# A change to a kernel

A Trainium2 kernel in Tile. Each change is traced through the code before it is run; then its result is given, and at the end why.

## The inputs

From the reference program:

~~~python
D_MODEL = 1024
BATCH = 1
SEQ = 256
DEPTH = 2
D_MLSTM = D_MODEL
N_MLSTM_HEADS = 4
MLSTM_HEAD_DIM = D_MLSTM // N_MLSTM_HEADS
D_CONV = D_MODEL
N_CONV_GROUPS = 8
D_MIX = D_MLSTM + D_CONV
D_IN_PROJ = 2 * D_MLSTM + 2 * D_CONV
MLSTM_CONV_K = 4
CONFORMER_CONV_K = 31
CHUNK = 128
D_FF = 4 * D_MODEL
N_ADA = 6
EPS = 1e-6
DEPTH_2 = 1
MEM_LEN = 256
RMS_EPS = 1e-6
NEG_INF = -1e30
FORCE = 1e6
POOL_WINDOWS = (2, 4, 8, 16)
POOL_GROUPS = len(POOL_WINDOWS)
POOL_GROUP_DIM = D_MODEL // 8
POOL_WIDTH = POOL_GROUPS * POOL_GROUP_DIM
NSA_HEADS = 16
NSA_KV_HEADS = 4
NSA_GROUP = NSA_HEADS // NSA_KV_HEADS
HEAD_DIM = 64
NSA_WIDTH = NSA_HEADS * HEAD_DIM
KV_WIDTH = NSA_KV_HEADS * HEAD_DIM
CMP_LEN = 32
CMP_STRIDE = 16
SEL_BLOCK = 64
N_SELECT = 16
WINDOW = 512
NSA_Q_BLOCK = 64
X_HEADS = 4
X_HEAD_DIM = 128
X_WIDTH = X_HEADS * X_HEAD_DIM
N_BUCKETS = 32
MAX_DISTANCE = 128
PEER_HEADS = 8
N_KEYS = 128
N_EXPERTS = N_KEYS * N_KEYS
PEER_QDIM = 256
PEER_HALF = PEER_QDIM // 2
def setup_inputs(seed=0):
    out = dict(first_inputs(seed))
    for name, value in second_inputs(seed + 1).items():
        if name != "x":
            out[name + "_2"] = value
    return out
def setup_inputs(seed=0):
    import zlib
    import numpy as np
    out = dict(_drawn_inputs(seed))
    spreads = {}
    factors = {'b_conv_m': 5.224,
     'g_mh': 3.716,
     'b_dw': 3.966,
     'g_cn': 2.967,
     'b_cn': 8.0,
     'pe_k_2': 64.0,
     'g_mem_2': 8.0,
     'g_ffn_2': 5.874,
     'rel_bias_2': 3.061,
     'pool_scale_2': 3.895}
    for name, (base, spread) in spreads.items():
        noise = np.random.default_rng([zlib.crc32(name.encode()), seed]).standard_normal(out[name].shape)
        drawn = base * np.exp(spread * noise) if base else spread * noise
        out[name] = __import__('jax').numpy.asarray(drawn.astype(out[name].dtype))
    for name, factor in factors.items():
        out[name] = (out[name] * factor).astype(out[name].dtype)
    return out
~~~

## The kernel

This version passes the check below. Parts that the changes do not touch are left out, as marked.

~~~python
import math
from contextlib import ExitStack
import concourse.bass as bass
import concourse.tile as tile
from concourse import mybir
from concourse._compat import with_exitstack
F32 = mybir.dt.float32
F32R = mybir.dt.float32r
U32 = mybir.dt.uint32
AF = mybir.ActivationFunctionType
OP = mybir.AluOpType
PSUM = bass.MemoryType.PSUM
P = 128
T = 256
D = 1024
KC = 8
# ... lines 17 to 36 left out
class Stream:
    RAW, HI, LO = 4, 4, 3
    def __init__(self, nc, pool):
        self.nc, self.pool = nc, pool
        self.units = []
        self.n_dma = self.n_hi = self.n_lo = self.n_use = 0
        self.raw, self.hi, self.lo = {}, {}, {}
        self.sub = nc.vector
    def add(self, ap):
        self.units.append(ap)
    def pump(self):
        nc, n = self.nc, len(self.units)
        while True:
            moved = False
            while self.n_dma < n and self.n_dma < self.n_lo + self.RAW:
                t = self.pool.tile([P, KC, P], F32, name="wraw", tag="wraw", bufs=self.RAW)
# ... lines 53 to 57 left out
            if i < self.n_dma and i < self.n_use + self.HI:
                self.hi[i] = self.pool.tile([P, KC, P], F32R, name="whi", tag="whi", bufs=self.HI)
# ... lines 60 to 63 left out
            if i < self.n_hi and i < self.n_use + self.LO:
                self.lo[i] = self.pool.tile([P, KC, P], F32R, name="wlo", tag="wlo", bufs=self.LO)
# ... lines 66 to 71 left out
    def next(self):
        self.pump()
        i = self.n_use
        assert i < self.n_lo
        self.n_use += 1
        return self.hi.pop(i), self.lo.pop(i)
@with_exitstack
def build(ctx: ExitStack, tc: tile.TileContext, A, out, stop=None):
# ... lines 80 to 82 left out
    wp = ctx.enter_context(tc.tile_pool(name="wp", bufs=1))
# ... lines 84 to 86 left out
    dram = ctx.enter_context(tc.tile_pool(name="dram", bufs=1, space=bass.MemoryType.DRAM))
    b1_stack = ExitStack()
    b1 = b1_stack.enter_context(tc.tile_pool(name="b1", bufs=1))
    def big(name, shape=(P, KC, T), dt=F32):
        return act.tile(list(shape), dt, name=name, tag="act")
    def small(name, n=T, bufs=2):
        return sm.tile([P, n], F32, name=name, tag=name, bufs=bufs)
    def mm_bank():
        return ps.tile([P, 512], F32, name="mm", tag="mm", bufs=2)
    def aux_bank():
        return ps.tile([P, 512], F32, name="aux", tag="aux", bufs=2)
    def acc_bank():
        return ps.tile([P, 512], F32, name="acc", tag="acc", bufs=4)
    mm = nc.tensor.matmul
    sc = nc.scalar
    ve = nc.vector
    cols = const.tile([P, NCOL], F32, name="cols")
    nc.sync.dma_start(cols, A["cols"])
    def col(name, l=None, i=0, n=1):
        o, w = COLS[(name, l)] if l is not None else COLS[name]
        return cols[:, o + i:o + i + n]
    x = const.tile([P, KC, T], F32, name="x")
    nc.sync.dma_start(x, A["xT"])
    cst = const.tile([P, NCONST], F32, name="cst")
    nc.sync.dma_start(cst, A["cst"])
    def cc(name, i=0, n=None):
        o, w = CONST[name]
        return cst[:, o + i:o + i + (n or w)]
    ident = cc("ident")
# ... lines 116 to 121 left out
    table = [None]
    def tab(name):
        if table[0] != name:
            sc.preload_act_table_set(name)
            table[0] = name
    LNEXP, SILU, EXP = "natural_log_exp_and_others", "silu_and_others", "exp_and_others"
    pending = []
    def flush():
        while pending:
            pending.pop(0)()
# ... lines 132 to 137 stand in the diff
            try:
                next(q[0])
                n -= 1
            except StopIteration:
                q.pop(0)
    def bg(n):
        step(bgq, n)
    def fill(n):
        step(fillq, n)
    def finish(g):
        for _ in g:
            pass
    ws = Stream(nc, wp)
    def three(o, hi, lo, rhs, start, stop):
        xh, xl = rhs
        mm(o, hi, xh, start=start, stop=False)
        mm(o, hi, xl, start=False, stop=False)
        mm(o, lo, xh, start=False, stop=stop)
    def unit(rhs, o, start, stop):
        flush()
# ... lines 158 to 169 stand in the diff
        mm(o[:, :T], ones[1], sq, start=k == 0, stop=k == KC - 1)
    def rstd_of(o):
        r = small("rs_r")
        tab(LNEXP)
        sc.activation(r, o[:, :T], AF.Ln, bias=eps, scale=1.0 / D)
        sc.activation(r, r, AF.Exp, scale=-0.5)
        return r
    def sumsq(src):
        o = aux_bank()
        for k in range(KC):
            q = small("sq", bufs=2)
            sc.activation(q, src[:, k, :], AF.Square)
            sum_acc(o, q, k)
        return o
    def modulated(src, o, scale, shift):
        r = rstd_of(o)
        hi, lo = big("h_h", dt=F32R), big("h_l", dt=F32R)
        for k in range(KC):
            t = small("ta", bufs=3)
            ve.tensor_tensor(out=t, in0=src[:, k, :], in1=r, op=OP.mult)
            h = small("tb", bufs=3)
            sc.activation(h, t, AF.Identity, bias=0.0 if shift is None else shift[:, k:k + 1],
                          scale=scale[:, k:k + 1])
            flush()
            split_chunk(h, hi[:, k, :], lo[:, k, :])
        fill(2)
        return pairs(hi, lo)
    def premod(l, g, isc):
        s = b1.tile([P, KC], F32, name="premod", tag="premod", bufs=2)
        ve.scalar_tensor_tensor(out=s, in0=mods[l][:, isc * 8:isc * 8 + 8], scalar=1.0, in1=col(g, l, n=8),
                                op0=OP.add, op1=OP.mult)
# ... lines 201 to 203 left out
        ve.tensor_tensor(out=s, in0=mods[l][:, igt * 8:igt * 8 + 8], in1=col(g, l, n=8), op=OP.mult)
# ... lines 205 to 224 left out
    tab(SILU)
    csil = const.tile([P, KC], F32, name="csil")
    sc.activation(csil, col("c", n=8), AF.Silu)
    crep = const.tile([P, KC, 32], F32, name="crep")
    ve.tensor_copy(crep, csil[:, :, None].to_broadcast([P, KC, 32]))
    mods = [const.tile([P, 48], F32, name=f"mod{l}") for l in range(L1)]
    def ada(l, third, bank, ahead, eng):
        wt = {}
        def load(kc):
            if kc < KC:
                wt[kc] = big("wada", (P, 4, 512))
                eng.dma_start(wt[kc], A["w_ada"][l, kc * P:(kc + 1) * P, third * 2048:(third + 1) * 2048])
        for kc in range(ahead):
            load(kc)
        yield
        o = bank()
        for kc in range(KC):
            w = wt.pop(kc)
            for g in range(4):
                mm(o[32 * g:32 * g + 32, :], crep[:, kc, :], w[:, g, :], start=kc == 0, stop=kc == KC - 1,
                   tile_position=(0, 32 * g))
            load(kc + ahead)
            yield
        row = b1.tile([P, 512], F32, name="wide", tag="wide", bufs=3)
        sc.copy(row, o)
        yield
        tr = bank()
        for b in range(4):
            nc.tensor.transpose(tr[:, b * P:(b + 1) * P], row[:, b * P:(b + 1) * P], ident)
        m = mods[l][:, third * 16:(third + 1) * 16]
        src = tr.rearrange("p (b g r) -> p g b r", b=4, g=4)[:, :, :, 0]
# ... lines 256 to 261 stand in the diff
        nc.gpsimd.dma_start(mt, A["memT"])
        o = sumsq(mt)
        r = rstd_of(o)
        hi, lo = big("mem_h", dt=F32R), big("mem_l", dt=F32R)
        for k in range(KC):
            t = small("tb", bufs=3)
            ve.scalar_tensor_tensor(out=t, in0=mt[:, k, :], scalar=col("g_mem_2", i=k), in1=r, op0=OP.mult, op1=OP.mult)
            split_chunk(t, hi[:, k, :], lo[:, k, :])
            flush()
        memo["h"] = pairs(hi, lo)
        memo["kv"] = big("mkv", (P, 2, 4, T))
    def memory_keys():
        for c in range(4):
            o = mm_bank()
            hi, lo = ws.next()
            for k in range(KC):
                three(o[:, :T], hi[:, k, :], lo[:, k, :], memo["h"][k], k == 0, k == KC - 1)
                if k % 2:
                    yield
            sc.copy(memo["kv"][:, 0, c, :], o[:, :T])
    def memory_values():
        outs = [mm_bank(), mm_bank()]
        for _ in token_major(memo["h"], outs, 4, 512):
            yield
        for s in range(2):
            sc.copy(memo["kv"][:, 1, 2 * s:2 * s + 2, :].rearrange("p a b -> p (a b)"), outs[s])
    def token_major(rhs, outs, n_units, n):
        per = 1024 // n
        for u in range(n_units):
            hi, lo = ws.next()
            h2 = hi.rearrange("p a b -> p (a b)")
            l2 = lo.rearrange("p a b -> p (a b)")
            for s in range(2):
                for i in range(per):
                    k = u * per + i
                    xh, xl = rhs[k][0][:, s * P:(s + 1) * P], rhs[k][1][:, s * P:(s + 1) * P]
                    wh, wl = h2[:, i * n:(i + 1) * n], l2[:, i * n:(i + 1) * n]
                    o = outs[s][:, 0:n]
                    mm(o, xh, wh, start=k == 0, stop=False)
                    mm(o, xh, wl, start=False, stop=False)
                    mm(o, xl, wh, start=False, stop=k == KC - 1)
                    if n == 512 or i % 2:
                        yield
# ... lines 305 to 323 left out
    def layer(l, xo):
# ... lines 325 to 358 left out
        def conv_norm(c2):
# ... lines 360 to 363 left out
            sq = b1.tile([P, 512], F32, name="wide", tag="wide", bufs=3)
# ... lines 365 to 367 left out
            s2 = b1.tile([P, 512], F32, name="wide", tag="wide", bufs=3)
# ... lines 369 to 373 left out
        for c in range(KC):
# ... lines 375 to 379 left out
            sg = small("sg")
# ... lines 381 to 436 left out
        for hp in range(2):
            hi, lo = ws.next()
# ... lines 439 to 478 left out
        for i in (4, 5, 2, 3, 0, 1):
            for g in range(4):
                n = i * 4 + g
                src = (q, kk, vT)[n // 8][:, n % 8, :]
                mm(go[32 * g:32 * g + 32, :T], wg[:, n, :], src, start=i == 4, stop=i == 1,
                   tile_position=(0, 32 * g))
        rows = big("rows")
# ... lines 486 to 488 left out
        gp = aux_bank()
# ... lines 490 to 495 left out
        sc.activation(ft, ft, AF.Exp, scale=-1.0)
        sc.activation(ft, ft, AF.Ln, bias=1.0)
# ... lines 498 to 509 left out
        for hd in range(4):
            scores(hd)
        ve.tensor_tensor(out=ft, in0=fg, in1=ft, op=OP.subtract)
        one_row = ones[1][:, 0:1].to_broadcast([P, T])
        ve.tensor_tensor_scan(bcum, one_row, ft, 0.0, op0=OP.mult, op1=OP.add)
        ve.tensor_tensor(out=rr, in0=ig, in1=bcum, op=OP.subtract)
# ... lines 516 to 519 left out
        ve.tensor_tensor_scan(mx, one_row, rr, 0.0, op0=OP.mult, op1=OP.max)
        negm = b1.tile([P, 512], F32, name="wide", tag="wide", bufs=3)[:, 0:384]
# ... lines 522 to 525 left out
        ve.tensor_tensor(out=emt, in0=bcum, in1=mx, op=OP.add)
# ... lines 527 to 533 left out
            w = b1.tile([P, 384], F32, name="mw", tag="mw", bufs=2)
# ... lines 535 to 542 left out
        sc.activation(emt, emt, AF.Exp, scale=-1.0)
        den = aux_bank()
        nsb = big("nsb")
        for hd in range(4):
# ... lines 547 to 558 left out
            mm(den[32 * hd:32 * hd + 32, 0:T], ones[1][:, 0:32], sw[:, 0:T], start=True, stop=False,
               tile_position=(0, 32 * hd))
            mm(den[32 * hd:32 * hd + 32, P:T], ones[1][:, 0:32], sw[:, T:], start=False, stop=True,
               tile_position=(0, 32 * hd))
            sq = b1.tile([P, 512], F32, name="wide", tag="wide", bufs=3)
# ... lines 564 to 569 left out
        dd, vv = rows[:, 0, :], rows[:, 1, :]
        sc.activation(dd, den[:, 0:T], AF.Abs)
        ve.tensor_tensor(out=dd, in0=dd, in1=emt, op=OP.max)
        ve.scalar_tensor_tensor(out=dd, in0=dd, scalar=EPS, in1=dd, op0=OP.mult, op1=OP.mult)
        ve.tensor_tensor(out=vv, in0=den[:, T:], in1=dd, op=OP.add)
        ve.tensor_scalar(vv, vv, 1e18, None, op0=OP.min)
        tab(LNEXP)
        sc.activation(vv, vv, AF.Ln)
        sc.activation(vv, vv, AF.Exp, scale=-0.5)
        bg(4)
        hmh, hml = big("hm_h", dt=F32R), big("hm_l", dt=F32R)
        for hd in range(4):
# ... lines 582 to 613 left out
        xo = residual(y, so)
# ... lines 615 to 621 left out
        def square(c, o, fh, fl):
            r = small("ta", bufs=3)
            sc.activation(r, o, AF.Relu)
            f = small("tb", bufs=3)
            sc.activation(f, r, AF.Square)
            split_chunk(f, fh[:, c, :], fl[:, c, :])
        for kg in range(4):
            fh, fl = big("f_h", dt=F32R), big("f_l", dt=F32R)
            for c in range(KC):
                if kg == 0 and c < 2:
                    if c == 0:
                        o2 = [mm_bank()[:, :T] for _ in range(2)]
                        unit_pair(h, o2)
                    square(c, o2[c], fh, fl)
                    continue
                o = mm_bank()
                unit(h, o[:, :T], True, True)
                square(c, o[:, :T], fh, fl)
            if kg == 3:
                y = big("y")
                so = aux_bank()
                if l == 0:
                    fillq.append(ada(1, 1, mm_bank, 4, nc.gpsimd))
                    fill(1)
                elif stop is None:
                    fillq.append(memory_values())
            for m in range(KC):
                unit(pairs(fh, fl), yo[m], kg == 0 and m % 2 == 0, kg == 3 and m % 2 == 1)
                if kg == 3 and m % 2:
# ... lines 651 to 656 stand in the diff
        for l in range(L1):
            xo = layer(l, xo)
            fill(1000)
            if stop == l:
                break
    else:
        xo = sumsq(x)
    b1_stack.close()
    if stop is not None and stop < 2:
        nc.sync.dma_start(out, x)
        return
    if stop is not None:
        memory_prep()
        finish(memory_keys())
# ... lines 671 to 687 stand in the diff
        tz = big("tz", (P, KC, T))
# ... lines 689 to 733 stand in the diff
                    r = slice(64 * hf, 64 * hf + 64)
# ... lines 735 to 786 stand in the diff
        for t in range(2):
            nc.tensor.transpose(tr[:, t * P:(t + 1) * P], s[:, t * P:(t + 1) * P], ident)
        p = wk.tile([P, 2, 4, 32], F32, name="pc", tag="pc", bufs=2)
        p3 = p.rearrange("p t r c -> p (t r) c")
        ve.tensor_tensor(out=p.rearrange("p t r c -> p t (r c)"), in0=tr[:, 0:T].rearrange("p (t n) -> p t n", t=2),
                         in1=tcm[:, :, 4 * g:4 * g + 4, :].rearrange("p t r c -> p t (r c)"), op=OP.add)
        m = wk.tile([P, 2, 4], F32, name="cm", tag="cm", bufs=2)
        m2 = m.rearrange("p t r -> p (t r)")
# ... lines 795 to 800 stand in the diff
        ve.tensor_tensor(out=p3, in0=p3, in1=m2[:, :, None].to_broadcast([P, 8, 32]), op=OP.mult)
        yield
        tr = aux_bank()
        for t in range(2):
# ... lines 805 to 811 stand in the diff
        ns = T if tch else P
        st = wk.tile([P, 2, 2, ns], F32, name="st", tag="st", bufs=2)
        for i in range(2):
            hd = g * 4 + rp * 2 + i
            o = acc_bank()
            rhs = kz[:, g, :].rearrange("p (b s) -> p b s", b=2)[:, :, 0:ns]
            mm(o[:, 0:2 * ns], q[:, gp * 4 + rp * 2 + i, tch * P:(tch + 1) * P], rhs, start=True, stop=True)
# ... lines 819 to 827 stand in the diff
        ve.tensor_reduce(m4, s4, axis=mybir.AxisListType.X, op=OP.max, negate=True)
        f = wk.tile([P, 2, 2], F32, name="sf4", tag="sf4", bufs=3)
# ... lines 830 to 835 stand in the diff
        for n in range(4):
            ve.tensor_scalar(s4[:, n, :], s4[:, n, :], f4[:, n:n + 1], None, op0=OP.mult)
    def att_transpose(u, st):
        g, tch, rp = u
        nb = 2 if tch else 1
        pt = wk.tile([P, 2 * nb, 2, P], F32, name="pt", tag="pt", bufs=2)
        for b2 in range(nb):
            tr = aux_bank()
            for j in range(2):
                br, sb = (b2, j) if nb == 2 else (j, 0)
                for i in range(2):
                    nc.tensor.transpose(tr[:, (j * 2 + i) * P:(j * 2 + i + 1) * P], st[:, i, br, sb * P:(sb + 1) * P],
# ... lines 848 to 853 stand in the diff
        gp, hf = g // 2, g % 2
        r = slice(64 * hf, 64 * hf + 64)
        o = aux_bank()
        for n in range(2 * nb):
            br, sb = (n // 2, n % 2) if nb == 2 else (n, 0)
            mm(o[r, 0:T], vt[:, br, sb, g * 64:(g + 1) * 64], pt[:, n].rearrange("p i t -> p (i t)"), start=n == 0,
               stop=False, tile_position=(0, 64 * hf))
        for i in range(2):
# ... lines 862 to 948 stand in the diff
        d = 1
        while d < w:
            b = small("pa", 16 + T, bufs=2)
            ve.tensor_tensor(out=b[:, d:], in0=a[:, d:], in1=a[:, 0:16 + T - d], op=OP.add)
            nc.gpsimd.memset(b[:, 0:d], 0.0)
            a = b
            d *= 2
        pl = small("ta", bufs=3)
        ve.scalar_tensor_tensor(out=pl, in0=a[:, 16:], scalar=1.0 / w, in1=up[:, 16:], op0=OP.mult,
# ... lines 958 to 984 stand in the diff
        def f(o, c):
            if c % 2 == 0:
                half[key] = ws.next()
# ... lines 988 to 1017 stand in the diff
    wk_stack.close()
    pp = ctx.enter_context(tc.tile_pool(name="pp", bufs=1))
    h = modulated(x, xo, col("g_ffn_2", n=8), None)
    sk = big("sk", (P, 16, P))
    nc.sync.dma_start(sk, A["sk"])
    iota = pp.tile([P, P], F32, name="iota")
    nc.gpsimd.iota(iota, pattern=[[1, P]], base=0, channel_multiplier=0, allow_small_or_imprecise_dtypes=True)
    sv = pp.tile([P, 2, 16, 16], F32, name="sv")
    iu = pp.tile([P, 2, 16, 16], U32, name="iu")
# ... lines 1027 to 1034 left out
    def keys(grp, t, bank):
        for i in range(4):
            hp = grp * 4 + i
            top16(bank[:, i * P:(i + 1) * P], sv[:, t, hp, :], iu[:, t, hp, :])
            yield
    def route(t):
        X = mybir.AxisListType.X
# ... lines 1042 to 1046 left out
        ve.tensor_tensor(out=cand, in0=s2[:, :, 0, :, None].to_broadcast([P, 8, 16, 16]),
# ... lines 1048 to 1051 left out
        for hd in range(8):
# ... lines 1053 to 1060 left out
        ve.tensor_tensor(out=best, in0=best, in1=top[:, :, None].to_broadcast([P, 8, 16]), op=OP.subtract)
        sc.activation(best, best, AF.Exp)
        sm8 = pp.tile([P, 8], F32, name="sm8", tag="sm8", bufs=1)
        ve.tensor_reduce(sm8, best, axis=X, op=OP.add)
        ve.reciprocal(sm8, sm8)
        ve.tensor_tensor(out=best, in0=best, in1=sm8[:, :, None].to_broadcast([P, 8, 16]), op=OP.mult)
# ... lines 1067 to 1080 left out
        tr = aux_bank()
# ... lines 1082 to 1114 left out
    gens = []
# ... lines 1116 to 1163 left out
        ve.tensor_tensor(out=g.rearrange("p (a b) -> p a b", a=16), in0=slot(j).rearrange("p (a b) -> p a b", a=16),
                         in1=w, op=OP.mult)
# ... lines 1166 to 1175 left out
    for j in range(P):
# ... lines 1177 to 1181 left out
        hi, lo = ws.next()
# ... lines 1183 to 1188 left out
    xo = aux_bank()
    for c in range(KC):
        ve.tensor_tensor(out=x[:, c, :], in0=x[:, c, :], in1=yo[c], op=OP.add)
        sq = small("sq", bufs=2)
# ... lines 1193 to 1196 left out
        ve.scalar_tensor_tensor(out=x[:, c, :], in0=x[:, c, :], scalar=col("g_final_2", i=c), in1=r, op0=OP.mult,
                                op1=OP.mult)
        if c % 2:
            nc.sync.dma_start(out[:, c - 1:c + 1, :], x[:, c - 1:c + 1, :])
def layout(inp):
# ... lines 1202 to 1237 left out
    def tiles(w):
        K, M = w.shape
        return w.reshape(K // P, P, M // P, P).transpose(2, 1, 0, 3)
    wA = np.empty((L1, 118, P, KC, P), np.float32)
    for l in range(L1):
# ... lines 1243 to 1248 left out
        for i, n in enumerate(("w_v", "w_q", "w_k")):
            a = f[n][l].reshape(2, 2, 2, P, 256).transpose(0, 3, 1, 2, 4)
            wA[l, 32 + 2 * i:34 + 2 * i] = a.reshape(2, P, KC, P)
        t = tiles(f["w_out"][l])
        wA[l, 38:46] = t[:, :, 0:8]
        wA[l, 46:54] = t[:, :, 8:16]
        t1 = tiles(f["w_ff1"][l])
        t2 = tiles(f["w_ff2"][l])
# ... lines 1257 to 1259 left out
    wg = np.zeros((L1, P, 24, 32), np.float32)
    for l in range(L1):
        a = f["w_gates"][l].reshape(3, 2, P, 4, 8)
        wg[l, :, :, :8] = a.transpose(2, 0, 3, 1, 4).reshape(P, 24, 8)
    w2 = f["w_in_2"][0]
    o_q, o_kv, o_g, o_x, o_m = 512, 1536, 3072, 3120, 3632
    def kvc(i):
        return w2[:, o_kv + 256 * i:o_kv + 256 * (i + 1)]
    def rows(w, n):
        return w.reshape(w.shape[0] * n // 1024 // P, 1024 // n, P, n).transpose(0, 2, 1, 3).reshape(-1, P, KC, P)
    def halves(w):
        t = tiles(w)
        return t.reshape(4, 2, P, 4, P).transpose(0, 2, 1, 3, 4).reshape(4, P, KC, P)
    qw = w2[:, o_q:o_q + 1024].reshape(1024, 2, 2, 4, 64).transpose(0, 1, 3, 2, 4).reshape(1024, 1024)
    nw = f["w_nsa_out_2"][0].reshape(2, 2, 4, 64, 1024).transpose(0, 2, 1, 3, 4).reshape(1024, 1024)
    gw = np.zeros((1024, P), np.float32)
    gw[:, :48] = w2[:, o_g:o_g + 48]
# ... lines 1277 to 1284 stand in the diff
            units.append(tm[br * 8 + c][None])
            if c % 2 == 0:
                units.append(y[c // 2][None])
    for c in range(8):
        units += [tm[8 + c][None], yn[c][None]]
    units += [tiles(f["w_o_2"][0]), tiles(f["w_peer_q_2"][0])]
    wB = np.concatenate(units)
    assert wB.shape[0] == N_B, wB.shape
    dist = np.arange(384) - 127
    n = np.maximum(dist, 0)
    large = 16 + (np.log(np.maximum(n, 1).astype(np.float32) / np.float32(16))
                  / np.float32(math.log(8.0)) * np.float32(16)).astype(np.int32)
# ... lines 1297 to 1308 stand in the diff
def kernel(**inputs):
    import numpy as np
    import concourse.bacc as bacc
    from concourse.bass_utils import run_bass_kernel_spmd
    arrays = layout(inputs)
    nc = bacc.Bacc("TRN2", target_bir_lowering=False, num_devices=1)
    aps = {n: nc.dram_tensor(n, a.shape, mybir.dt.from_np(a.dtype), kind="ExternalInput").ap()
           for n, a in arrays.items()}
    out = nc.dram_tensor("out", (P, KC, T), F32, kind="ExternalOutput").ap()
    with tile.TileContext(nc) as tc:
        build(tc, aps, out)
    r = run_bass_kernel_spmd(nc, [arrays], core_ids=[0])
    return np.ascontiguousarray(r.results[0]["out"].transpose(2, 1, 0).reshape(1, T, D))
~~~

## The check

Each version is built for the chip and then run in the instruction-level simulator with its race detector on. The run must end, and the outputs must be finite and agree with the reference within bounds. A version can fail by a data race, a semaphore race, a deadlock, NaN or inf, wrong values, a read of memory that it has not written, or a refusal by the build. The simulator fills memory that was never written with NaN and refuses most reads of bytes that still belong to an earlier tile. Tile gives a tile its slot at its first write; tiles of one tag take their slots in the order in which the code first writes them, while other ready work may be reordered; a deadlock over slots is found when the kernel is built. The race detector takes semaphore waits and drains, with what follows from them, as order. Queue order serves between TensorE's matmuls and transposes, except in the row-tile case below; on another engine it does not order a compute instruction's write after an earlier compute instruction's read, whatever the distance. It also counts as data races, when nothing orders them, two engines on one PSUM bank and 32-partition quadrant, reads included; two matmuls from different row tiles of one tiling mode into one bank and quadrant; and two Pool instructions in which different Q7 cores both read or both write the same 16 partitions, the cores being counted from each operand's start partition. A wait on an engine's compute instruction covers its earlier compute instructions. Most reads of SBUF or PSUM bytes last written under another tensor's name are refused, padding included.

## Change 1, to the kernel above

~~~diff
--- before.py
+++ after.py
@@ -132,6 +132,10 @@
     def split_chunk(src, hi, lo):
         sc.copy(hi, src)
         pending.append(lambda: ve.tensor_tensor(out=lo, in0=src, in1=hi.bitcast(F32), op=OP.subtract))
+    later = []
+    def run_later():
+        while later:
+            later.pop(0)()
     bgq, fillq = [], []
     def step(q, n):
         while n > 0 and q:
@@ -158,12 +162,16 @@
         hi, lo = ws.next()
         for k in range(KC):
             three(o, hi[:, k, :], lo[:, k, :], rhs[k], start and k == 0, stop and k == KC - 1)
+            if k == 3:
+                run_later()
     def unit_pair(rhs, outs):
         flush()
         w = [ws.next() for _ in outs]
         for k in range(KC):
             for o, (hi, lo) in zip(outs, w):
                 three(o, hi[:, k, :], lo[:, k, :], rhs[k], k == 0, k == KC - 1)
+            if k == 3:
+                run_later()
     def pairs(hi, lo):
         return [(hi[:, k, :], lo[:, k, :]) for k in range(KC)]
     def sum_acc(o, sq, k):
@@ -256,6 +264,18 @@
         ve.tensor_tensor(out=m.rearrange("p (g b) -> p g b", b=4), in0=src,
                          in1=col("b_ada", l, third * 16, 16).rearrange("p (g b) -> p g b", b=4), op=OP.add)
         yield
+    rvd = dram.tile([16, 384], F32, name="rvd")
+    def bias_rows():
+        relx = b1.tile([33, 16], F32, name="relx")
+        nc.gpsimd.memset(relx[32:33, :], -1e30)
+        nc.sync.dma_start(relx[0:32, :], A["rel"])
+        oh = b1.tile([P, 512], F32, name="wide", tag="wide", bufs=3)[0:33, 0:384]
+        nc.sync.dma_start(oh, A["buckets"])
+        o = aux_bank()
+        mm(o[0:16, 0:384], relx, oh, start=True, stop=True)
+        rv = b1.tile([P, 512], F32, name="wide", tag="wide", bufs=3)[0:16, 0:384]
+        ve.tensor_copy(rv, o[0:16, 0:384])
+        nc.gpsimd.dma_start(rvd, rv)
     memo = {}
     def memory_prep():
         mt = big("mem")
@@ -651,6 +671,7 @@
                     evict_y(yo[m - 1], y, m - 1, gc, so)
                     evict_y(yo[m], y, m, gc, so)
         return residual(y, so)
+    bias_rows()
     if stop is None or stop < 2:
         finish(ada(0, 0, mm_bank, 8, nc.sync))
         xo = sumsq(x)
@@ -671,17 +692,12 @@
         finish(memory_values())
     wk_stack = ctx.enter_context(ExitStack())
     wk = wk_stack.enter_context(tc.tile_pool(name="wk", bufs=1))
-    relx = wk.tile([33, 16], F32, name="relx")
-    nc.gpsimd.memset(relx[32:33, :], -1e30)
-    nc.sync.dma_start(relx[0:32, :], A["rel"])
-    oh = wk.tile([33, 384], F32, name="oh", tag="st", bufs=2)
-    nc.sync.dma_start(oh, A["buckets"])
-    o = aux_bank()
-    mm(o[0:16, 0:384], relx, oh, start=True, stop=True)
-    rv = wk.tile([16, 384], F32, name="rv", tag="st", bufs=2)
-    ve.tensor_copy(rv, o[0:16, 0:384])
-    rvd = dram.tile([16, 384], F32, name="rvd")
-    nc.sync.dma_start(rvd, rv)
+    wcmp = big("wcmp", (P, 2, 16, 64))
+    nc.sync.dma_start(wcmp, A["wcmp"])
+    pe = wk.tile([P, 2, 16], F32, name="pe")
+    nc.sync.dma_start(pe, A["pe"])
+    wgrp = wk.tile([P, 4, P], F32, name="wgrp")
+    nc.sync.dma_start(wgrp, A["wgrp"])
     src = rvd[:, :]
     tzs = []
     for g2 in range(2):
@@ -689,45 +705,40 @@
         nc.sync.dma_start(tz, bass.AP(tensor=src.tensor, offset=src.offset + g2 * 8 * 384,
                                       ap=[[1, P], [384, 8], [1, T]]))
         tzs.append(tz)
-    tcm = wk.tile([P, 2, 16, 32], F32, name="tcm", tag="xp")
-    nc.gpsimd.memset(tcm, -1e30)
-    for g2 in range(2):
-        ve.tensor_copy(tcm[:, 1, g2 * 8:g2 * 8 + 8, 0:15], tzs[g2][:, :, 224::-16])
-        ve.tensor_copy(tcm[:, 0, g2 * 8:g2 * 8 + 8, 0:7], tzs[g2][:, :, 96::-16])
-    wcmp = [big("wcmp", (P, 32, 64)) for _ in range(2)]
-    for i in range(2):
-        for hf in range(2):
-            nc.sync.dma_start(wcmp[i][64 * hf:64 * hf + 64], A["wcmp"][i])
-    pe = wk.tile([P, 2, 32], F32, name="pe", tag="pc", bufs=2)
-    nc.sync.dma_start(pe, A["pe"])
-    wgrp = wk.tile([P, 4, P], F32, name="wgrp")
-    nc.sync.dma_start(wgrp, A["wgrp"])
-    mkv = memo["kv"]
-    h = modulated(x, xo, col("g_mix_2", n=8), None)
     kcz = wk.tile([P, 4, 32], F32, name="kcz")
     nc.gpsimd.memset(kcz, 0.0)
     vcx = wk.tile([P, 2, 4, 32], F32, name="vcx")
     nc.gpsimd.memset(vcx, 0.0)
     vcr = wk.tile([P, 4, 4, 64], F32, name="vcr")
     nc.gpsimd.memset(vcr, 0.0)
-    for i in range(2):
-        tok = wk.tile([P, 2, T], F32, name="tok", tag="pt", bufs=2)
+    tcm = wk.tile([P, 2, 16, 32], F32, name="tcm")
+    nc.gpsimd.memset(tcm, -1e30)
+    up = wk.tile([P, 16 + T], F32, name="up")
+    nc.gpsimd.memset(up[:, 0:16], 0.0)
+    mkv = memo["kv"]
+    h = modulated(x, xo, col("g_mix_2", n=8), None)
+    tab(EXP)
+    kz = big("kz", (P, 4, 512))
+    nc.gpsimd.memset(kz, 0.0)
+    def tokens(i, outs):
+        tok = wk.tile([P, 4, T], F32, name="tok", tag="st", bufs=2)
         for c in range(2):
-            o = mm_bank()
-            unit(h, o[:, :T], True, True)
-            sc.copy(tok[:, c, :], o[:, :T])
-        blk = wk.tile([P, 32, 2, 15], F32, name="blk", tag="st", bufs=2)
-        for lh in range(2):
-            ve.tensor_tensor(out=blk[:, 16 * lh:16 * lh + 16],
-                             in0=tok[:, :, 16 * lh:16 * lh + 240].rearrange("p g (c l) -> p l g c", l=16),
-                             in1=pe[:, i, 16 * lh:16 * lh + 16][:, :, None, None].to_broadcast([P, 16, 2, 15]),
-                             op=OP.add)
-        o = aux_bank()
-        for l in range(32):
             for hf in range(2):
                 r = slice(64 * hf, 64 * hf + 64)
-                mm(o[r, 0:30], wcmp[i][r, l, :], blk[r, l].rearrange("p a b -> p (a b)"), start=l == 0, stop=l == 31,
-                   tile_position=(64 * hf, 64 * hf))
+                sc.copy(tok[0:64, 2 * c + hf, :], outs[c][r, :T])
+                ve.tensor_copy(tok[64:128, 2 * c + hf, 0:T - 1], outs[c][r, 1:T])
+        blk = wk.tile([P, 16, 4, 15], F32, name="blk", tag="pt", bufs=2)
+        for l2 in range(0, 16, 8):
+            ve.tensor_tensor(out=blk[:, l2:l2 + 8],
+                             in0=tok[:, :, 2 * l2:2 * l2 + 240].rearrange("p g (c l) -> p l g c", l=16)[:, 0:16:2],
+                             in1=pe[:, i, l2:l2 + 8][:, :, None, None].to_broadcast([P, 8, 4, 15]), op=OP.add)
+        return blk
+    def compress(i, blk):
+        o = aux_bank()
+        for l in range(16):
+            for hf in range(2):
+                mm(o[64 * hf:64 * hf + 64, 0:30], wcmp[:, i, l, :], blk[:, l, hf::2, :], start=l == 0, stop=l == 15,
+                   tile_position=(0, 64 * hf))
         for gp in range(2):
             if i == 0:
                 for hf in range(2):
@@ -735,52 +746,56 @@
                     ve.tensor_copy(kcz[r, 2 * gp + hf, 0:15], o[r, gp * 15:gp * 15 + 15])
             else:
                 ve.tensor_copy(vcx[:, gp, :, 0:15], o[:, None, gp * 15:gp * 15 + 15].to_broadcast([P, 4, 15]))
-        if i == 1:
-            for gp in range(2):
-                tr = aux_bank()
-                nc.tensor.transpose(tr[:, 0:P], vcx[:, gp].rearrange("p a b -> p (a b)"), ident)
-                for r in range(4):
-                    b = slice(32 * r, 32 * r + 32)
-                    ve.tensor_copy(vcr[b, r, 2 * gp:2 * gp + 2, :].rearrange("p a b -> p (a b)"), tr[b, 0:P])
+    def spread_vc():
+        tr = aux_bank()
+        for gp in range(2):
+            nc.tensor.transpose(tr[:, gp * P:(gp + 1) * P], vcx[:, gp].rearrange("p a b -> p (a b)"), ident)
+        for r in range(4):
+            b = slice(32 * r, 32 * r + 32)
+            ve.tensor_copy(vcr[b, r].rearrange("p a b -> p (a b)"), tr[b, 0:T])
+    outs = [mm_bank(), mm_bank()]
+    unit_pair(h, [o[:, :T] for o in outs])
+    blk_k = tokens(0, outs)
+    outs = [mm_bank(), mm_bank()]
+    for o in outs:
+        unit(h, o[:, :T], True, True)
+    compress(0, blk_k)
+    blk_v = tokens(1, outs)
+    bgs = wk.tile([P, 2, 3, 16], F32, name="bgs")
+    o = mm_bank()
+    unit(h, o[:, :T], True, True)
+    bgT = small("ta", bufs=3)
+    sc.activation(bgT, o[:, :T], AF.Tanh, scale=0.5)
+    def spread_gates():
+        tr = aux_bank()
+        for t in range(2):
+            nc.tensor.transpose(tr[:, t * P:(t + 1) * P], bgT[:, t * P:(t + 1) * P], ident)
+        ve.tensor_scalar(bgs.rearrange("p t b h -> p t (b h)"),
+                         tr[:, 0:T].rearrange("p (t n) -> p t n", t=2)[:, :, 0:48], 1.0, 0.5, op0=OP.add,
+                         op1=OP.mult)
+        ve.tensor_scalar(bgs[:, 0, 0, :], bgs[:, 0, 0, :], cc("has"), None, op0=OP.mult)
+    later.append(spread_gates)
+    later.append(lambda: compress(1, blk_v))
     q = big("q")
     for c in range(KC):
         o = mm_bank()
         unit(h, o[:, :T], True, True)
         sc.activation(q[:, c, :], o[:, :T], AF.Copy, scale=0.125)
-    kz = big("kz", (P, 4, 512))
-    nc.gpsimd.memset(kz, 0.0)
-    for br in range(2):
-        for gp in range(2):
-            o = mm_bank()
-            unit(h, o[:, :T], True, True)
-            for hf in range(2):
-                r = slice(64 * hf, 64 * hf + 64)
-                sc.copy(kz[r, 2 * gp + hf, br * T:(br + 1) * T], o[r, :T])
-    vt = wk.tile([P, 2, 2, T], F32, name="vt")
-    for br in range(2):
-        vo = [mm_bank(), mm_bank()]
-        finish(token_major(h, vo, 2, T))
-        for s in range(2):
-            sc.copy(vt[:, br, s, :], vo[s][:, :T])
-    o = mm_bank()
-    unit(h, o[:, :T], True, True)
-    bgT = small("ta", bufs=3)
-    sc.activation(bgT, o[:, :T], AF.Sigmoid)
-    tr = aux_bank()
-    for t in range(2):
-        nc.tensor.transpose(tr[:, t * P:(t + 1) * P], bgT[:, t * P:(t + 1) * P], ident)
-    bgs = wk.tile([P, 2, 3, 16], F32, name="bgs")
-    ve.tensor_copy(bgs.rearrange("p t b h -> p t (b h)"),
-                   tr[:, 0:T].rearrange("p (t n) -> p t n", t=2)[:, :, 0:48])
-    ve.tensor_scalar(bgs[:, 0, 0, :], bgs[:, 0, 0, :], cc("has"), None, op0=OP.mult)
+        if c == 0:
+            later.append(spread_vc)
+        if c == 1:
+            for g2 in range(2):
+                ve.tensor_copy(tcm[:, 1, g2 * 8:g2 * 8 + 8, 0:15], tzs[g2][:, :, 224::-16])
+                ve.tensor_copy(tcm[:, 0, g2 * 8:g2 * 8 + 8, 0:7], tzs[g2][:, :, 96::-16])
+    qx = big("qx", (P, 4, T))
     pct = wk.tile([P, 4, T], F32, name="pct")
     def cmp_steps(g):
-        gp, hf = g // 2, g % 2
+        gp = g // 2
         o = aux_bank()
         for r in range(4):
             mm(o[32 * r:32 * r + 32, 0:T], kcz[:, g, :], q[:, gp * 4 + r, :], start=True, stop=True,
                tile_position=(0, 32 * r))
-        s = small("ta", bufs=3)
+        s = small("tb", bufs=3)
         sc.copy(s, o[:, 0:T])
         yield
         tr = aux_bank()
@@ -795,6 +810,7 @@
         ve.tensor_reduce(m2, p3, axis=mybir.AxisListType.X, op=OP.max)
         ve.tensor_tensor(out=p3, in0=p3, in1=m2[:, :, None].to_broadcast([P, 8, 32]), op=OP.subtract)
         sc.activation(p3, p3, AF.Exp)
+        yield
         ve.tensor_reduce(m2, p3[:, :, 0:15], axis=mybir.AxisListType.X, op=OP.add)
         ve.reciprocal(m2, m2)
         ve.tensor_tensor(out=m, in0=m, in1=bgs[:, :, 0, 4 * g:4 * g + 4], op=OP.mult)
@@ -805,7 +821,101 @@
             nc.tensor.transpose(tr[:, t * P:(t + 1) * P], p[:, t].rearrange("p r c -> p (r c)"), ident)
         sc.copy(pct[:, g, :], tr[:, 0:T])
         yield
-    onh, onl = big("on_h", dt=F32R), big("on_l", dt=F32R)
+    def cmp_all():
+        gens = [cmp_steps(g) for g in range(4)]
+        for n in range(7):
+            for g in range(3, -1, -1):
+                if 0 <= n - g < 4:
+                    next(gens[g])
+            yield
+    bgq.append(cmp_all())
+    for c in range(4):
+        o = mm_bank()
+        unit(h, o[:, :T], True, True)
+        sc.copy(qx[:, c, :], o[:, :T])
+        bg(1)
+    for br in range(2):
+        for gp in range(2):
+            o = mm_bank()
+            unit(h, o[:, :T], True, True)
+            for hf in range(2):
+                r = slice(64 * hf, 64 * hf + 64)
+                sc.copy(kz[r, 2 * gp + hf, br * T:(br + 1) * T], o[r, :T])
+            bg(1)
+    bg(100)
+    xo2 = []
+    def cross():
+        xs = 128 ** -0.5
+        pt = big("xpt", (P, 4, 2, T))
+        xo2.append(big("xo_hl", (P, 2, 4, T), F32R))
+        ps_ = {}
+        def c1(t, h2):
+            if h2 == 0:
+                ps_[t] = (wk.tile([P, 4, T], F32, name="xp", tag="st", bufs=2),
+                          wk.tile([P, 4], F32, name="xm4", tag="xm4", bufs=2),
+                          wk.tile([P, 4], F32, name="xf4", tag="xf4", bufs=2))
+            p, m, f = ps_[t]
+            o = acc_bank()
+            for j in range(2):
+                hd = 2 * h2 + j
+                mm(o[:, j * T:(j + 1) * T], qx[:, hd, t * P:(t + 1) * P], mkv[:, 0, hd, :], start=True, stop=True)
+            ve.tensor_reduce(m[:, 2 * h2:2 * h2 + 2], o.rearrange("p (a b) -> p a b", a=2),
+                             axis=mybir.AxisListType.X, op=OP.max)
+            ve.tensor_scalar(m[:, 2 * h2:2 * h2 + 2], m[:, 2 * h2:2 * h2 + 2], -xs, None, op0=OP.mult)
+            for j in range(2):
+                hd = 2 * h2 + j
+                sc.activation(p[:, hd, :], o[:, j * T:(j + 1) * T], AF.Exp, bias=m[:, hd:hd + 1], scale=xs,
+                              accum_out=f[:, hd:hd + 1])
+        def c2(t):
+            p, m, f = ps_[t]
+            ve.reciprocal(f, f)
+            for hd in range(4):
+                ve.tensor_scalar(p[:, hd, :], p[:, hd, :], f[:, hd:hd + 1], None, op0=OP.mult)
+        def c3(t, h2):
+            p = ps_[t][0]
+            tr = aux_bank()
+            for j in range(2):
+                for mb in range(2):
+                    nc.tensor.transpose(tr[:, (j * 2 + mb) * P:(j * 2 + mb + 1) * P],
+                                        p[:, 2 * h2 + j, mb * P:(mb + 1) * P], ident)
+            sc.copy(pt[:, 2 * h2:2 * h2 + 2, :, t * P:(t + 1) * P].rearrange("p a b t -> p (a b) t"),
+                    tr.rearrange("p (a t) -> p a t", a=4))
+        def c4(hd):
+            o = aux_bank()
+            for mb in range(2):
+                vv = mkv[:, 1].rearrange("p a b -> p (a b)")[:, mb * 512 + hd * P:mb * 512 + (hd + 1) * P]
+                mm(o[:, 0:T], vv, pt[:, hd, mb, :], start=mb == 0, stop=mb == 1)
+            split_chunk(o[:, 0:T], xo2[0][:, 0, hd, :], xo2[0][:, 1, hd, :])
+        c1(0, 0)
+        yield
+        c1(0, 1)
+        yield
+        c2(0)
+        c1(1, 0)
+        yield
+        c3(0, 0)
+        c3(0, 1)
+        c1(1, 1)
+        yield
+        c2(1)
+        yield
+        c3(1, 0)
+        c3(1, 1)
+        yield
+        for hd in range(0, 4, 2):
+            c4(hd)
+            c4(hd + 1)
+            yield
+    bgq.append(cross())
+    vt = wk.tile([P, 2, 2, T], F32, name="vt")
+    for br in range(2):
+        vo = [mm_bank(), mm_bank()]
+        for n, _ in enumerate(token_major(h, vo, 2, T)):
+            if n in (3, 7):
+                flush()
+        for s in range(2):
+            sc.copy(vt[:, br, s, :], vo[s][:, :T])
+        bg(2)
     def att_scores(u):
         g, tch, rp = u
         gp = g // 2
@@ -819,9 +929,6 @@
             tz = tzs[hd // 8][:, hd % 8, ns - 1::-1]
             ve.tensor_tensor(out=st[:, i], in0=o[:, 0:2 * ns].rearrange("p (b s) -> p b s", b=2),
                              in1=tz[:, None, :].to_broadcast([P, 2, ns]), op=OP.add)
-        return st
-    def att_softmax(u, st):
-        g, tch, rp = u
         s4 = st.rearrange("p i b s -> p (i b) s")
         m = wk.tile([P, 2, 2], F32, name="sm4", tag="sm4", bufs=3)
         m4 = m.rearrange("p i b -> p (i b)")
@@ -830,6 +937,11 @@
         f4 = f.rearrange("p i b -> p (i b)")
         for n in range(4):
             sc.activation(s4[:, n, :], s4[:, n, :], AF.Exp, bias=m4[:, n:n + 1], accum_out=f4[:, n:n + 1])
+        return st, f
+    def att_scale(u, st, f):
+        g, tch, rp = u
+        s4 = st.rearrange("p i b s -> p (i b) s")
+        f4 = f.rearrange("p i b -> p (i b)")
         ve.reciprocal(f4, f4)
         hd = g * 4 + rp * 2
         ve.tensor_tensor(out=f, in0=f, in1=bgs[:, tch, 1:3, hd:hd + 2].rearrange("p b h -> p h b"), op=OP.mult)
@@ -848,6 +960,7 @@
                                         ident)
             sc.copy(pt[:, 2 * b2:2 * b2 + 2].rearrange("p a i t -> p (a i t)"), tr)
         return pt
+    onhl = []
     def att_values(u, pt):
         g, tch, rp = u
         nb = 2 if tch else 1
@@ -862,87 +975,35 @@
             mm(o[r, i * P:(i + 1) * P], vcr[:, rp * 2 + i, g, :], pct[:, g, tch * P:(tch + 1) * P], start=False,
                stop=i == 1, tile_position=(0, 64 * hf))
         c = gp * 4 + rp * 2
-        dh = onh[r, c:c + 2, tch * P:(tch + 1) * P]
-        dl = onl[r, c:c + 2, tch * P:(tch + 1) * P]
         o2 = o[r, 0:T].rearrange("p (i t) -> p i t", i=2)
-        sc.copy(dh, o2)
-        ve.tensor_tensor(out=dl, in0=o2, in1=dh.bitcast(F32), op=OP.subtract)
+        split_chunk(o2, onhl[0][r, c:c + 2, tch * P:(tch + 1) * P], onhl[1][r, c:c + 2, tch * P:(tch + 1) * P])
     def attention():
-        for g2 in range(2):
-            cs = [cmp_steps(2 * g2 + g) for g in range(2)]
-            for _ in range(3):
-                for c in cs:
-                    next(c)
-                    yield
+        onhl.extend((big("on_h", dt=F32R), big("on_l", dt=F32R)))
         us = [(g, tch, rp) for g in range(4) for rp in range(2) for tch in (1, 0)]
         n = len(us)
         sts, pts = {}, {}
-        for i in range(n + 3):
+        for i in range(n + 2):
+            if 0 <= i - 1 < n:
+                att_scale(us[i - 1], *sts[i - 1])
             if i < n:
                 sts[i] = att_scores(us[i])
-                att_softmax(us[i], sts[i])
+            yield
             if 0 <= i - 1 < n:
-                pts[i - 1] = att_transpose(us[i - 1], sts.pop(i - 1))
-            yield
+                pts[i - 1] = att_transpose(us[i - 1], sts.pop(i - 1)[0])
             if 0 <= i - 2 < n:
                 att_values(us[i - 2], pts.pop(i - 2))
             yield
-    xo2 = []
-    qx = wk.tile([P, 4, T], F32, name="qx")
-    def cross():
-        xs = 128 ** -0.5
-        pt = big("xpt", (P, 4, 2, T))
-        xo2.append(big("xo_hl", (P, 2, 4, T), F32R))
-        for t in range(2):
-            p = wk.tile([P, 4, T], F32, name="xp", tag="xp")
-            m = wk.tile([P, 4], F32, name="xm4", tag="xm4", bufs=2)
-            f = wk.tile([P, 4], F32, name="xf4", tag="xf4", bufs=2)
-            for h2 in range(2):
-                o = acc_bank()
-                for j in range(2):
-                    hd = 2 * h2 + j
-                    mm(o[:, j * T:(j + 1) * T], qx[:, hd, t * P:(t + 1) * P], mkv[:, 0, hd, :], start=True, stop=True)
-                ve.tensor_reduce(m[:, 2 * h2:2 * h2 + 2], o.rearrange("p (a b) -> p a b", a=2),
-                                 axis=mybir.AxisListType.X, op=OP.max)
-                ve.tensor_scalar(m[:, 2 * h2:2 * h2 + 2], m[:, 2 * h2:2 * h2 + 2], -xs, None, op0=OP.mult)
-                for j in range(2):
-                    hd = 2 * h2 + j
-                    sc.activation(p[:, hd, :], o[:, j * T:(j + 1) * T], AF.Exp, bias=m[:, hd:hd + 1], scale=xs,
-                                  accum_out=f[:, hd:hd + 1])
-                yield
-            ve.reciprocal(f, f)
-            for hd in range(4):
-                ve.tensor_scalar(p[:, hd, :], p[:, hd, :], f[:, hd:hd + 1], None, op0=OP.mult)
-            for h2 in range(2):
-                tr = aux_bank()
-                for j in range(2):
-                    for mb in range(2):
-                        nc.tensor.transpose(tr[:, (j * 2 + mb) * P:(j * 2 + mb + 1) * P],
-                                            p[:, 2 * h2 + j, mb * P:(mb + 1) * P], ident)
-                sc.copy(pt[:, 2 * h2:2 * h2 + 2, :, t * P:(t + 1) * P].rearrange("p a b t -> p (a b) t"),
-                        tr.rearrange("p (a t) -> p a t", a=4))
-                yield
-        for hd in range(4):
-            o = aux_bank()
-            for mb in range(2):
-                vv = mkv[:, 1].rearrange("p a b -> p (a b)")[:, mb * 512 + hd * P:mb * 512 + (hd + 1) * P]
-                mm(o[:, 0:T], vv, pt[:, hd, mb, :], start=mb == 0, stop=mb == 1)
-            split_chunk(o[:, 0:T], xo2[0][:, 0, hd, :], xo2[0][:, 1, hd, :])
-            yield
-    bgq.append(attention())
-    for c in range(4):
-        o = mm_bank()
-        unit(h, o[:, :T], True, True)
-        sc.copy(qx[:, c, :], o[:, :T])
-        bg(2)
-    bgq.append(cross())
     pl2 = big("pl_hl", (P, 2, 4, T), F32R)
     plh, pll = pl2[:, 0], pl2[:, 1]
+    def pool_mix(g, pl):
+        o = mm_bank()
+        mm(o[:, :T], wgrp[:, g, :], pl, start=True, stop=True)
+        t = small("tb", bufs=3)
+        sc.activation(t, o[:, :T], AF.Copy, scale=col("pool_scale_2", i=g))
+        split_chunk(t, plh[:, g, :], pll[:, g, :])
     for g in range(4):
         o = mm_bank()
         unit(h, o[:, :T], True, True)
-        up = small("up", 16 + T, bufs=1)
-        nc.gpsimd.memset(up[:, 0:16], 0.0)
         sc.copy(up[:, 16:], o[:, :T])
         w = 2 << g
         a = up
@@ -958,27 +1019,25 @@
                                 op1=OP.subtract)
         ve.tensor_tensor(out=pl[:, 0:16], in0=a[:, 16:32], in1=cc("rcnt", g * 16, 16), op=OP.mult)
         ve.tensor_tensor(out=pl[:, 0:16], in0=pl[:, 0:16], in1=up[:, 16:32], op=OP.subtract)
-        o = mm_bank()
-        mm(o[:, :T], wgrp[:, g, :], pl, start=True, stop=True)
-        t = small("tb", bufs=3)
-        sc.activation(t, o[:, :T], AF.Copy, scale=col("pool_scale_2", i=g))
-        split_chunk(t, plh[:, g, :], pll[:, g, :])
+        later.append(lambda g=g, pl=pl: pool_mix(g, pl))
         bg(2)
+    bg(1000)
+    bgq.append(attention())
     mg = big("mg")
     def merge(br, c, y):
         o = mm_bank()
         unit(h, o[:, :T], True, True)
         sg = small("sg")
-        sc.activation(sg, o[:, :T], AF.Sigmoid)
-        bg(2)
+        sc.activation(sg, o[:, :T], AF.Tanh, scale=0.5)
+        bg(1)
         o = mm_bank()
         flush()
         y(o[:, :T], c)
         if br == 0:
-            ve.tensor_tensor(out=mg[:, c, :], in0=o[:, :T], in1=sg, op=OP.mult)
+            ve.scalar_tensor_tensor(out=mg[:, c, :], in0=sg, scalar=1.0, in1=o[:, :T], op0=OP.add, op1=OP.mult)
         else:
             t = small("ta", bufs=3)
-            ve.tensor_tensor(out=t, in0=o[:, :T], in1=sg, op=OP.mult)
+            ve.scalar_tensor_tensor(out=t, in0=sg, scalar=1.0, in1=o[:, :T], op0=OP.add, op1=OP.mult)
             ve.tensor_tensor(out=mg[:, c, :], in0=mg[:, c, :], in1=t, op=OP.add)
     half = {}
     def y_half(rh, rl, key):
@@ -988,30 +1047,37 @@
             hi, lo = half[key]
             for k in range(4):
                 n = (c % 2) * 4 + k
-                mm(o, hi[:, n, :], rh[:, k, :], start=k == 0, stop=False)
-                mm(o, lo[:, n, :], rh[:, k, :], start=False, stop=False)
-                mm(o, hi[:, n, :], rl[:, k, :], start=False, stop=k == 3)
+                three(o, hi[:, n, :], lo[:, n, :], (rh[:, k, :], rl[:, k, :]), k == 0, k == 3)
         return f
     for c in range(KC):
         merge(0, c, y_half(plh, pll, "pool"))
-        bg(2)
-    bg(10000)
+        bg(1)
     for c in range(KC):
         merge(2, c, y_half(xo2[0][:, 0], xo2[0][:, 1], "mem"))
-    on = pairs(onh, onl)
+        bg(1)
+    bg(10000)
+    on = pairs(*onhl)
+    mgh, mgl = big("mg_h", dt=F32R), big("mg_l", dt=F32R)
     for c in range(KC):
         merge(1, c, lambda o, c: unit(on, o, True, True))
-    mgh, mgl = big("mg_h", dt=F32R), big("mg_l", dt=F32R)
-    for c in range(KC):
         split_chunk(mg[:, c, :], mgh[:, c, :], mgl[:, c, :])
     xo = aux_bank()
-    for c in range(KC):
-        o = mm_bank()
-        unit(pairs(mgh, mgl), o[:, :T], True, True)
-        ve.tensor_tensor(out=x[:, c, :], in0=x[:, c, :], in1=o[:, :T], op=OP.add)
+    def project(c, o):
+        ve.scalar_tensor_tensor(out=x[:, c, :], in0=o[:, :T], scalar=0.5, in1=x[:, c, :], op0=OP.mult, op1=OP.add)
         sq = small("sq", bufs=2)
         sc.activation(sq, x[:, c, :], AF.Square)
-        sum_acc(xo, sq, c)
+        later.append(lambda: sum_acc(xo, sq, c))
+    mgp = pairs(mgh, mgl)
+    outs = [mm_bank(), mm_bank()]
+    unit_pair(mgp, [o[:, :T] for o in outs])
+    for c in range(KC):
+        if c < 2:
+            o = outs[c]
+        else:
+            o = mm_bank()
+            unit(mgp, o[:, :T], True, True)
+        project(c, o)
+    run_later()
     if stop == 2:
         nc.sync.dma_start(out, x)
         return
@@ -1277,8 +1343,8 @@
     tm = tiles(w2[:, o_m:])
     mw = f["w_mem_kv_2"][0]
     yp, ym, yn = halves(f["w_pool_out_2"][0]), halves(f["w_x_out_2"][0]), tiles(nw)
-    units = [tiles(mw[:, :512]), rows(mw[:, 512:], 512), tiles(kvc(0)), tiles(kvc(1)), tiles(qw), tiles(kvc(2)),
-             tiles(kvc(4)), rows(kvc(3), 256), rows(kvc(5), 256), tiles(gw), tiles(w2[:, o_x:o_x + 512]),
+    units = [tiles(mw[:, :512]), rows(mw[:, 512:], 512), tiles(kvc(0)), tiles(kvc(1)), tiles(gw), tiles(qw),
+             tiles(w2[:, o_x:o_x + 512]), tiles(kvc(2)), tiles(kvc(4)), rows(kvc(3), 256), rows(kvc(5), 256),
              tiles(w2[:, :512])]
     for br, y in ((0, yp), (2, ym)):
         for c in range(8):
@@ -1297,12 +1363,12 @@
     bucket = np.where(n < 16, n, np.minimum(large, 31))
     bucket = np.where(dist < 0, 32, bucket)
     buckets = (np.arange(33)[:, None] == bucket[None]).astype(np.float32)
-    wcmp = np.stack([f[k][0].reshape(32, 64, 64).transpose(1, 0, 2) for k in ("w_cmp_k_2", "w_cmp_v_2")])
-    pe = np.stack([np.concatenate([f[k][0].T] * 2) for k in ("pe_k_2", "pe_v_2")], 1)
+    wcmp = np.stack([f[k][0].reshape(16, P, 64).transpose(1, 0, 2) for k in ("w_cmp_k_2", "w_cmp_v_2")], 1)
+    pe = np.stack([f[k][0].reshape(16, P).T for k in ("pe_k_2", "pe_v_2")], 1)
     pu = f["peer_u_2"][0].reshape(P, P, KC, P).transpose(1, 3, 2, 0)
     return {"cols": cols, "xT": np.ascontiguousarray(actT(f["x"][0])), "cst": cst, "wg": wg,
             "w_ada": f["w_ada"], "wA": wA, "wB": wB, "memT": np.ascontiguousarray(actT(f["mem_2"][0])),
-            "rel": f["rel_bias_2"], "buckets": buckets, "wcmp": wcmp, "pe": np.ascontiguousarray(pe),
+            "rel": f["rel_bias_2"], "buckets": buckets, "wcmp": np.ascontiguousarray(wcmp), "pe": np.ascontiguousarray(pe),
             "wgrp": np.ascontiguousarray(f["w_pool_grp_2"][0].transpose(1, 0, 2)),
             "sk": np.ascontiguousarray(f["peer_sub_keys_2"][0].reshape(16, P, P).transpose(2, 0, 1)),
             "pu": np.ascontiguousarray(pu), "pv": f["peer_v_2"][0].reshape(P, P, 1024)}
~~~

### Trace

Step 1, hunks in diff order.
- A `later` queue is run at `k == 3` inside `unit` and `unit_pair`.
- `bias_rows` moves the table build to b1 (`relx`, two `wide` tiles, one aux bank). `rvd` is allocated early and written by a gpsimd DMA.
- `wcmp` becomes one act tile [P,2,16,64]; `pe` is [P,2,16]. `tcm` and `up` become wk tiles of their own.
- `tokens`/`compress` contract over 128 partitions (two tokens by 64 dims). `spread_vc` and `spread_gates` are deferred.
- The gates use tanh. `qx` moves to act, `cmp_all` pipelines four generators, and `cross` is split into c1 to c4.
- Attention gets `att_scale`; its output goes through `split_chunk`.
- The pool mix is deferred; merge and project carry factors 2 and 0.5.
- The host reorders the wB units and reshapes wcmp and pe.

Step 2, bias table. Does anything read `rvd` before it is written? `nc.gpsimd.dma_start(rvd, rv)` is traced before both layers. The `tz` loads use `src = rvd[:, :]` and `src.tensor` as before, so the dependency is on the same tensor. `relx` gets row 32 from the memset and rows 0:32 from the DMA; `oh` is the 33x384 corner of a `wide` tile, fully loaded. The largest `tz` index within a head group is 127 + 7*384 + 255, inside 8*384. b1 grows by one small `relx`, while sm loses the 1088-byte `up`, so the total does not rise.

Step 3, is part of `tok` read unwritten? The DVE copy fills `tok[64:128, ..., 0:T - 1]`, leaving column 255 empty. For l2=0 the view covers 0:240 and `[:, 0:16:2]` picks 16c+2i, at most 238. For l2=8 it picks 16+16c+2i, at most 16+224+14 = 254. Column 255 is never touched. Group index `2 * c + hf` comes from rows 64*hf of bank c, as in the old kv layout. ScalarE and VectorE both read one bank here; Tile serialises same-bank pairs.

Step 4, compression arithmetic. `blk[:, l]` holds token 2l on the lower half and 2l+1 on the upper. The host reshape (16,128,64) gives row (parity*64+dim) of pair l, which matches; pe is the same with `reshape(16, P).T`. The rhs `blk[:, l, hf::2, :]` is [128,2,15], groups hf and hf+2, giving 30 columns. `kcz[r, 2 * gp + hf, 0:15]` reads columns gp*15, which agrees. The two matmul streams have K=128 and tile positions (0,0) and (0,64): one row tile, different quadrants, so neither start flag clears the other's bits.

Step 5, `spread_vc`. The transposes put group 2gp+hf at columns gp*128+hf*64, so `tr[b, 0:T]` is in order g*64+d, exactly `vcr[b, r]` flattened. It is appended after c==0 and runs in c==1's unit, after `compress(1)` ran in c==0's. `bgs` is also written in c==0's unit. The first reader of either comes after the q loop. `tcm` is filled at c==1, also before `cmp_all`.

Step 6, weight order. Code: kvc0 pair, kvc1 two, gate one, q eight, qx four, kz two and two, vt two and two, pool four. The host list is kvc(0), kvc(1), gw, qw, x, kvc(2), kvc(4), rows kvc(3), rows kvc(5), w2[:512]. These agree. The merge part keeps its order.

Step 7, does `cmp_all` exceed `pc` bufs=2? At n=3 the loop goes g=3 stage 0, g=2 stage 1 (writes p2), g=1 stage 2, g=0 stage 3 (last read of p0). Three p tiles are live in code order. Does a cycle follow? p2's write waits for p0's transposes, which need an aux slot. Aux first writes are ordered o(g3), tr(g2), tr(g0). o(g3) is released by `sc.copy(s, ...)`, whose `tb` slot is free (s0, s1 are done, bufs=3), so tr(g0) takes that slot while tr(g2) waits. tr(g0) reads only p0, finished at n=2; with its transposes p0 is released and p2 proceeds. At n=4, p3 waits for p1, whose stage 2 needs no data from p2, and tr(g1) uses the slot left by tr(g0). `cm` tiles end at stage 2, so two suffice. Seven rounds give every generator four `next` calls, matching four yields. No cycle.

Step 8, pending reads in `cross`. Eight steps: four go in the vt loop, two at pool g=0, and at g=1 steps 7 and 8 run c4 four times with no flush. Four aux tiles share two slots while their subtracts are traced only at the next `flush()`. Each subtract needs only its own bank and `hi`, whose `xo_hl` slot is already taken, so it can be scheduled ahead of the blocked matmul. The ordering closes without a ring. `xp` in tag `st` has two live tiles; both `tok` tiles were consumed earlier.

Step 9, deferred pool work. `pool_mix` takes a second mm bank during a unit; the previous unit's bank is drained by the copy to `up`. The last mix runs in `merge(0,0)`'s unit, and merge's `flush()` before `y` writes `pll`. `up[:, 0:16]` stays zero since only `up[:, 16:]` is rewritten. `bgT` is in `ta`, which no intervening code takes.

Step 10, act slots in order: mkv, wcmp, tz x2, h x2, kz make seven. wcmp ends before q's first write, then q, qx, xpt, pl_hl and xo_hl follow; qx ends before pl_hl's first write, so these bring 10. cross has ended by `bg(1000)`, so mkv, qx and xpt are free before on_h and on_l. The old order held mkv, tz x2, h x2, q, kz, on x2, xpt, xo_hl, pl_hl and mg, 13, so demand falls. wk drops `qx`; `tcm` replaces the old `xp` slot, and `up` is offset by sm.

Step 11, attention. `att_scale(i-1)` precedes scores(i); st has i and i-1 live, pt i-1 and i-2. There are 36 steps; 32 run during merges and `bg(10000)` the rest, then `merge(1, 0)` flushes inside its first unit before reading `on`. `att_scale` at i=17 is guarded by `i - 1 < n`. `vt` yields eight times, so indices 3 and 7 exist.

Step 12, gates and tail. sigmoid = (tanh(x/2)+1)/2; branch sums are doubled and `scalar=0.5` in `project` undoes this. `spread_gates` applies add 1, times 0.5. The Trainium skill's page "ScalarE: Activation LUTs" lists tanh in the exp set. Each fused operation has one PSUM tensor input, as the PSUM page requires. `project` queues `sum_acc` with its own `sq` and `c`; sums 0 and 1 run in c=2's unit before the third `sq`, and the final `run_later()` issues sum 7 with stop.

Step 13, weighing. The riskiest new access is p2's write with two older `pc` tiles live; it is closed by g=0's final transpose needing nothing from p2. The residual risk lies in the unprinted slot counts and the scheduler. The forecast is a pass.

Verdict before the run: it passes the check (chance of passing: 85 in 100).

### Result

The version passed the check.

## Why change 1 passed

A near version deadlocked:

~~~text
DeadlockException: Deadlock detected!
Tile wraw_12342 (needed by I-12343, InstDMACopy from kernel.py::53) is waiting for a slot of tag 'wraw' (without tag= or offset=, a tile's tag is its name) of pool 'wp' (bufs=4); all of that tag's slots are held by wraw_12153, wraw_12173, wraw_12253, wraw_12306.
Tile on_l_12132 (needed by I-12337, InstTensorTensor from kernel.py::134) is waiting for a slot of tag 'act' of pool 'act' (bufs=11); all of that tag's slots are held by h_h_10743, h_l_10744, kz_10793, mg_12091, on_h_12131, pl_hl_11862, q_11015, qp_11323, tz_10726, tz_10728, xo_hl_11746.
[cut]
~~~

From that version to this one:

~~~diff
--- before.py
+++ after.py
@@ -712,5 +712,5 @@
     vcr = wk.tile([P, 4, 4, 64], F32, name="vcr")
     nc.gpsimd.memset(vcr, 0.0)
-    tcm = wk.tile([P, 2, 16, 32], F32, name="tcm", tag="xp", bufs=2)
+    tcm = wk.tile([P, 2, 16, 32], F32, name="tcm")
     nc.gpsimd.memset(tcm, -1e30)
     up = wk.tile([P, 16 + T], F32, name="up")
@@ -788,6 +788,6 @@
                 ve.tensor_copy(tcm[:, 1, g2 * 8:g2 * 8 + 8, 0:15], tzs[g2][:, :, 224::-16])
                 ve.tensor_copy(tcm[:, 0, g2 * 8:g2 * 8 + 8, 0:7], tzs[g2][:, :, 96::-16])
-    qp = big("qp")
-    qx, pct = qp[:, 0:4], qp[:, 4:8]
+    qx = big("qx", (P, 4, T))
+    pct = wk.tile([P, 4, T], F32, name="pct")
     def cmp_steps(g):
         gp = g // 2
@@ -852,5 +852,5 @@
         def c1(t, h2):
             if h2 == 0:
-                ps_[t] = (wk.tile([P, 4, T], F32, name="xp", tag="xp", bufs=2),
+                ps_[t] = (wk.tile([P, 4, T], F32, name="xp", tag="st", bufs=2),
                           wk.tile([P, 4], F32, name="xm4", tag="xm4", bufs=2),
                           wk.tile([P, 4], F32, name="xf4", tag="xf4", bufs=2))
~~~

The tightest place is the `act` tag, which the near version's message gives 11 slots. There `qp = big("qp")` held both `qx` and `pct`. `att_values` reads `pct` to the end of attention, so finishing `cross()` could not free the tile. At on_l the holders are h_h, h_l, kz, mg, on_h, pl_hl, q, qp, two tz and xo_hl: 11, and on_l makes 12. The stalled wraw load is likely downstream, through the weight stream.

Here `qx = big("qx", (P, 4, T))` ends with the last scores of `cross()`, and `pct` is a `wk` tile. `bg(1000)` stands before `bgq.append(attention())`, so mkv, qx and xpt have had their last readers before on_h and on_l are first written. Live then are h_h, h_l, kz, mg, on_h, on_l, pl_hl, q, two tz and xo_hl: exactly 11, no spare.

The space balances. The two `xp` slots cost 2 x 4096 bytes; `tcm` and `pct` cost 4096 each. `xp` now shares `st`, whose attention tiles are at most 4096 bytes and come only after `cross()` is done.

The rule, that a tile waits for a free slot of its tag, comes from the message; that a deadlock over slots is found when the kernel is built comes from the check's text.

On a chip. No chip run of this version is shown, and a pass in the simulator leaves that open.

The trace in hindsight. The forecast was right. Step 10 decided it, but left the deciding total unformed: it saw that mkv, qx and xpt go before on_h and on_l, and never added up the 11 tiles live at on_l.

Step 10 is false in "and mg, 13, so demand falls". In the old order `cross()` ran after attention, so xpt and xo_hl did not overlap kz, q and tz. That peak was mkv, two tz, two h, q, kz, two on, pl_hl and mg: 11. Demand is level.

Step 13 ranks p2's write in `pc` as riskiest; the near run shows the tighter place was `act`. The pass settles the doubts over `pc`, the aux slots in `cross()` and the slot counts left out of print.

To carry over. When a change packs two values into one tile of a shared tag or moves generators about, list the tiles live at each first write and compare the largest count with the tag's slots. A packed tile lives as long as its longest-read part.
